# A change to a kernel

A Trainium2 kernel in raw Bass. Each change is traced through the code before it is run; then its result is given, and at the end why.

## The inputs

From the reference program:

~~~python
D_MODEL = 1024
BATCH = 1
SEQ = 2048
DEPTH = 1
A_HEADS = 4
A_DK = 128
A_DV = 128
A_QK = A_HEADS * A_DK
A_WIDTH = A_HEADS * A_DV
CHUNK = 64
B_HEADS = 8
B_KV_HEADS = 2
B_HEAD_DIM = 64
B_GROUP = B_HEADS // B_KV_HEADS
B_WIDTH = B_HEADS * B_HEAD_DIM
B_KV = B_KV_HEADS * B_HEAD_DIM
WINDOW = 128
BLOCK = 128
MIX_WIDTH = A_WIDTH + B_WIDTH
D_FF = -(-8 * D_MODEL // (3 * 256)) * 256
EPS = 1e-6
IN_SIZES = (A_QK, A_QK, A_WIDTH, A_WIDTH, B_WIDTH, B_KV, B_KV)
IN_COLS = sum(IN_SIZES)
SPLITS = tuple(int(s) for s in np.cumsum(IN_SIZES)[:-1])
kernel_name = 'hymba_hgrn2_swa_sink_alibi_block'
_drawn_inputs = setup_inputs
def setup_inputs(seed: int = 0) -> dict:
    key = jax.random.key(seed)
    ks = jax.random.split(key, 13)
    f32 = jnp.float32
    nrm = lambda k, shape, scale: jax.random.normal(k, shape, f32) * scale
    return {
        'x': jax.random.normal(ks[0], (BATCH, SEQ, D_MODEL), f32),
        'ln1_g': 1.0 + nrm(ks[1], (DEPTH, D_MODEL), 0.02),
        'w_in': nrm(ks[2], (DEPTH, D_MODEL, IN_COLS), D_MODEL ** -0.5),
        'lb_logits': nrm(ks[3], (DEPTH + 1, A_QK), 0.1),
        'hgrn_norm_g': 1.0 + nrm(ks[4], (DEPTH, A_WIDTH), 0.02),
        'attn_sinks': nrm(ks[5], (DEPTH, B_HEADS), 0.5),
        'attn_norm_g': 1.0 + nrm(ks[6], (DEPTH, B_WIDTH), 0.02),
        'w_out': nrm(ks[7], (DEPTH, MIX_WIDTH, D_MODEL), MIX_WIDTH ** -0.5),
        'ln2_g': 1.0 + nrm(ks[8], (DEPTH, D_MODEL), 0.02),
        'w_gate': nrm(ks[9], (DEPTH, D_MODEL, D_FF), D_MODEL ** -0.5),
        'w_up': nrm(ks[10], (DEPTH, D_MODEL, D_FF), D_MODEL ** -0.5),
        'w_down': nrm(ks[11], (DEPTH, D_FF, D_MODEL), D_FF ** -0.5),
        'final_g': 1.0 + nrm(ks[12], (D_MODEL,), 0.02),
    }
def setup_inputs(seed=0):
    import zlib
    import numpy as np
    out = dict(_drawn_inputs(seed))
    spreads = {}
    factors = {'lb_logits': 8.0,
     'hgrn_norm_g': 8.0,
     'attn_sinks': 3.336,
     'attn_norm_g': 4.602,
     'ln2_g': 4.975,
     'final_g': 2.888}
    for name, (base, spread) in spreads.items():
        noise = np.random.default_rng([zlib.crc32(name.encode()), seed]).standard_normal(out[name].shape)
        drawn = base * np.exp(spread * noise) if base else spread * noise
        out[name] = __import__('jax').numpy.asarray(drawn.astype(out[name].dtype))
    for name, factor in factors.items():
        out[name] = (out[name] * factor).astype(out[name].dtype)
    return out
~~~

## The kernel

This version passes the check below. Parts that the changes do not touch are left out, as marked.

~~~python
from contextlib import ExitStack
import concourse.bass as bass
from concourse import mybir
F32 = mybir.dt.float32
F32R = mybir.dt.float32r
I32 = mybir.dt.int32
ALU = mybir.AluOpType
ACT = mybir.ActivationFunctionType
AX_X = mybir.AxisListType.X
P = 128
T = 512
TB = T // P
CHUNK = 64
NCH = T // CHUNK
HEADS = 4
KV = 2
PAIRS = 4
BLOCK = 128
EPS = 1e-6
MASKED = -1e30
STEPS = PAIRS * TB
IN_GROUPS = 22
K_SLOT, V_SLOT = 0, 2
Q_SLOT = (1, 3, 8, 13)
F_SLOT = (4, 9, 14, 18)
SPLIT = 7
OUT_A = 22
A_UNITS = 4
A_KS = ((0, 1), (2, 4), (5, 6), (3, 7))
A_PLAN = {22: (0, 1), 23: (2,), 24: (4, 5), 25: (6,), 26: (7, 3)}
A_LAST = (1, 4, 6, 3)
XT_SLOT = 19
SLOTS = 27
SCORE, PROBS, P_TURN, PV = 2, 3, 4, 5
BV_TURN = 3
SWA_SUM, SWA_MUL = 21, 22
KEY_PRODUCTS, V_TURN, KEYS, UPDATE, OUTPUT, NORM_SUM, NORM_MUL = 2, 3, 3, 4, 5, 6, 7
PREP_PART = 3
FINAL_SUM, FINAL_TURN = 0, 2
def unit_made_at(slot):
    return {23: None, 24: 25, 25: 26, 26: None}.get(slot, slot + 2)
def column_of(slot):
    if slot == K_SLOT:
        return 2560
    if slot == V_SLOT:
        return 2688
    if slot in Q_SLOT:
        return 2048 + P * Q_SLOT.index(slot)
    a, part = head_part(slot)
    return (512, 0, 1024, 1536)[part] + P * a
def head_part(slot):
    for a, first in enumerate(F_SLOT):
        if 0 <= slot - first < 4:
            return a, slot - first
    return None, None
def head_at(slot, offset):
    return F_SLOT.index(slot - offset) if slot - offset in F_SLOT else None
def step_at(slot, first):
    return slot - first if 0 <= slot - first < STEPS else None
def is_first(n):
    return isinstance(n, int) and n == 0
def block_program(nc, x, ln1_g, w_in, lb_logits, hgrn_norm_g, attn_sinks, attn_norm_g, w_out, ln2_g,
                  w_gate, w_up, w_down, final_g, out):
    S, D = x.shape[1], x.shape[2]
    FF = w_gate.shape[2]
    NSB = S // T
    KD = D // P
    KF = FF // P
    CS = D // P
    assert S % T == 0 and KD == 8 and KF % 2 == 0 and TB == CS // 2
    DOWN_PARTS = [min(8, KF - k) for k in range(0, KF, 8)]
    ND = len(DOWN_PARTS)
    OUT_B = OUT_A + A_UNITS
    FFN0 = OUT_B + CS - 4
    DOWN0 = FFN0 + 2 * KF
    UNITS = DOWN0 + CS * ND
    assert DOWN_PARTS[1] == 8
    assert UNITS % 2 == 0 and DOWN0 % 2 == 0 and FFN0 % 2 == 0 and (2 * ND) % 2 == 0
    UH = UNITS // 2
    GROUPS = DOWN0
    DPARTS = CS * ND
# ... lines 82 to 89 left out
    with ExitStack() as ctx:
        def sb(name, shape, dt=F32):
            return ctx.enter_context(nc.sbuf_tensor(name, shape, dt))
        def sem(name):
            return ctx.enter_context(nc.semaphore(name))
        def sems(name, n):
            return [sem(f"{name}{i}") for i in range(n)]
        h = sb("h", [P, KD, T])
        uhi = sb("uhi", [P, KD, T], F32R)
        ulo = sb("ulo", [P, KD, T], F32R)
        raw = [sb(f"raw{i}", [P, 8, P]) for i in range(2)]
        whi = [sb(f"whi{i}", [P, 8, P], F32R) for i in range(2)]
        wlo = [sb(f"wlo{i}", [P, 8, P], F32R) for i in range(2)]
        xs = [sb(f"xs{i}", [P, D]) for i in range(2)]
        os_ = [sb(f"os{i}", [P, D]) for i in range(2)]
        kk = sb("kk", [P, 2, KV, T + BLOCK], F32R)
        vals = sb("vals", [P, TB + 1, KV * 64])
        kstz = sb("kstz", [P, TB, 2, P])
        g1row = sb("g1row", [P, D])
        state = sb("state", [P, HEADS, P])
        gu = [sb(f"gu{i}", [P, T]) for i in range(2)]
        dist = sb("dist", [P, 2 * BLOCK])
        dist0 = sb("dist0", [P, 2 * BLOCK])
        ident = sb("ident", [P, P])
        ones = sb("ones", [P, P])
        causal = sb("causal", [P, P])
        g2 = sb("g2", [P, KD]); gf = sb("gf", [P, KD])
        ga = sb("ga", [P, HEADS]); gb = sb("gb", [P, PAIRS])
        lbl = sb("lbl", [P, 2, HEADS]); lbs = sb("lbs", [P, 4, HEADS])
        f_mul = sb("f_mul", [P, HEADS]); f_add = sb("f_add", [P, HEADS])
# ... lines 120 to 129 left out
        ctx.enter_context(nc.sbuf_tensor("arena", [P, 2 * KF, T], F32))
# ... lines 131 to 134 left out
        if len(free_tiles) < 28:
            extra = ctx.enter_context(nc.sbuf_tensor("extra", [P, 28 - len(free_tiles), T], F32))
            base = nc.sbuf_base - 4 * T * (28 - len(free_tiles))
            free_tiles += [base + 4 * T * k for k in range(28 - len(free_tiles))]
        def tile(name, shape=(P, T), dt=F32):
            return nc.alloc_sbuf_tensor_at(name, list(shape), dt, offset=free_tiles.pop(0))
        forget, key, cuminv, gateq, ivT, iv, sqo = (
            tile(n) for n in ("forget", "key", "cuminv", "gateq", "ivT", "iv", "sqo"))
        kstate = forget
        amask = tile("amask", (P, TB, P))
# ... lines 145 to 160 left out
        M = [ctx.enter_context(nc.psum_tensor(f"M{i}", [P, T], F32)) for i in range(4)]
        X = [ctx.enter_context(nc.psum_tensor(f"X{i}", [P, T], F32)) for i in range(4)]
        LAST_BANKS = (X[2:4], M[2:4], M[0:2], X[0:2])
        s_par = sem("s_par")
        s_idn = sem("s_idn")
        s_ini = sem("s_ini")
# ... lines 167 to 240 left out
        s_ktr = sem("s_ktr")
        s_kz = sem("s_kz")
        s_a = sem("s_a")
        s_am = sem("s_am")
        s_upd = sem("s_upd")
        s_st = sem("s_st")
        s_scar = sem("s_scar")
        s_o = sem("s_o")
# ... lines 249 to 261 left out
        s_up = sems("s_up", 2)
        s_silu = sems("s_silu", 2)
        s_prod = sems("s_prod", 2)
        s_ahi = sems("s_ahi", 2)
        s_alo = sems("s_alo", 2)
        s_h2 = sems("s_h2", 2)
        s_h2sq = sems("s_h2sq", 2)
        s_h2acc = sems("s_h2acc", 2)
        s_fin = sems("s_fin", 2)
        s_ftr = sem("s_ftr")
        s_osa = sem("s_osa")
        s_osb = sem("s_osb")
        INI, DST = 10, 4
        block = ctx.enter_context(nc.Block())
        def wait_group_read(eng, it, slot):
            a, part = head_part(slot)
            if slot == K_SLOT:
                eng.wait_ge(s_k, it * 4 + 4)
            elif slot == V_SLOT:
                eng.wait_ge(s_bvT, it + 1)
            elif slot in Q_SLOT:
                eng.wait_ge(s_q, it * 2 * PAIRS + 2 * Q_SLOT.index(slot) + 2)
            else:
                eng.wait_ge((s_tf, s_qs, s_iv, s_gs)[part], it * HEADS + a + 1)
        def wait_unit_used(eng, it, n):
            eng.wait_ge(s_group, it * GROUPS + n - 1)
        def over_superblocks(eng, prologue, body):
            prologue()
            if NSB > 1:
                with eng.Fori(0, NSB - 1) as it:
                    body(it, False)
            body(NSB - 1, True)
# ... lines 294 to 296 left out
            def load(it, s, k, src, nb=8, dst=None):
                if not is_first(it * UH + k):
                    sp.wait_ge(s_lo[s], it * UH + k)
                sp.dma_start(raw[s][:, 0:nb, :] if dst is None else dst, src).then_inc(s_raw[s], 16)
            def load_x(it, b, dst, done):
                sp.dma_start(dst[:, :], x_t[bass.ds(it * TB + b, 1), :, :].rearrange("o p d -> (o p) d")
                             ).then_inc(done, 16)
            def load_half(it, half, b):
                if half:
                    sp.wait_ge(s_xtr, it * 2 * TB + b + 1)
                else:
                    sp.wait_ge(s_ptr0, it * 2 * TB + 2 * TB)
                sp.dma_start(xh[b], x_half[bass.ds(it * TB + b, 1), half:half + 1, :, :].rearrange("o h p d -> (o h p) d")
                             ).then_inc(s_xh[b], 16)
            def load_in(it, units):
                for n in units:
                    load(it, n % 2, n // 2, w_in_k[:, :, column_of(n):column_of(n) + P])
# ... lines 314 to 325 left out
            def prologue():
                load_in(0, (1,))
                for b in range(2, TB):
                    load_x(0, b, first_x[b], s_x0[b])
                load_in(0, range(2, SPLIT + 2))
# ... lines 331 to 360 left out
        def _(pe):
            mm, tr = nc.tensor.matmul, nc.tensor.transpose
            def product(bank, s, hi, lo, kb, first, last):
                mm(bank, whi[s][:, kb, :], hi, start=first, stop=False)
                mm(bank, whi[s][:, kb, :], lo, start=False, stop=False)
                return mm(bank, wlo[s][:, kb, :], hi, start=False, stop=last)
            def spread(bank, factors, done):
                for b in range(TB):
                    last = mm(bank[:, b * P:(b + 1) * P], factors[:, b:b + 1].broadcast_to([P, P]), ident[:, :],
                              start=True, stop=True)
                last.then_inc(done, 1)
            def sums_spread(bank, squares, done):
                mm(bank[:, :], ones[:, :], squares, start=True, stop=True).then_inc(done, 1)
            def sums(bank, squares, done):
                for b in range(TB):
                    last = mm(bank[:, b:b + 1], squares[:, b * P:(b + 1) * P], ones[:, 0:1], start=True, stop=True)
                last.then_inc(done, 1)
            def prep(it, b, tile=xs[1]):
                pe.wait_ge(s_xn, it * TB + b + 2)
                for half in range(2):
                    if not is_first(it * 2 * TB + 2 * b):
                        pe.wait_ge(s_xulo, it * 2 * TB + 2 * b - 1 + half)
                    for c in range(4):
                        k = 4 * half + c
                        last = tr(X[2 + half][:, c * P:(c + 1) * P], tile[:, k * P:(k + 1) * P], ident[:, :])
                    last.then_inc(s_ptr0, 1)
            def group(it, slot):
                if slot >= 3:
                    wait_group_read(pe, it, slot - 3)
                elif slot < 2:
                    pe.wait_ge(s_h2[slot], it * (KD // 2) + 1)
                pe.wait_ge(s_lo[slot % 2], it * UH + slot // 2 + 1)
                if slot == 0:
                    pe.wait_ge(s_xulo, it * 2 * TB + 2 * TB)
                for k in range(KD):
                    last = product(M[slot % 3][:, :], slot % 2, uhi[:, k, :], ulo[:, k, :], k,
                                   k == 0, k == KD - 1)
                last.then_inc(s_group, 1)
# ... lines 399 to 414 left out
            def v_values(it):
                pe.wait_ge(s_bvT, it + 1)
                if not is_first(it):
                    pe.wait_ge(s_rroot, it * 2)
                for b in range(TB):
                    last = tr(X[1][:, b * P:(b + 1) * P], ivT[:, b * P:(b + 1) * P], ident[:, :])
                last.then_inc(s_vtr, 1)
            def scores(it, i):
# ... lines 423 to 429 left out
                for par in range(2):
                    for part in range(2):
                        last = mm(X[0][:, par * 2 * BLOCK:(par + 1) * 2 * BLOCK],
                                  qs[p % 2][par][:, b * P:(b + 1) * P],
                                  kk[:, part, p // 2, b * P:b * P + 2 * BLOCK], start=(part == 0), stop=(part == 1))
                last.then_inc(s_score, 1)
            def p_turn(it, i):
                pe.wait_ge(s_prob, it * STEPS + i + 1)
                if i:
                    pe.wait_ge(s_pT, it * STEPS + i)
                else:
                    pe.wait_ge(s_vals, it + 1)
                for n in range(4):
                    last = tr(X[1][:, n * P:(n + 1) * P], pr[i % 2][:, n * P:(n + 1) * P], ident[:, :])
                last.then_inc(s_ptr, 1)
            def pv(it, i):
                p, b = divmod(i, TB)
                g = p // 2
                pe.wait_ge(s_pT, it * STEPS + i + 1)
                if b == 0 and p:
                    pe.wait_ge(s_oT, it * PAIRS + p)
                for par in range(2):
                    for kb in range(2):
                        last = mm(M[3][64 * par:64 * par + 64, b * P:(b + 1) * P],
                                  vals[:, b + kb, 64 * g:64 * g + 64],
                                  pT[i % 2][:, (2 * par + kb) * P:(2 * par + kb + 1) * P],
                                  start=(kb == 0), stop=(kb == 1))
                last.then_inc(s_pv, 1)
            def iv_turn(it, a):
                pe.wait_ge(s_iv, it * HEADS + a + 1)
                if a:
                    pe.wait_ge(s_ya, it * HEADS + a)
                else:
                    pe.wait_ge(s_osb, it * TB + 1)
                for b in range(TB):
                    last = tr(X[3][:, b * P:(b + 1) * P], ivT[:, b * P:(b + 1) * P], ident[:, :])
                last.then_inc(s_ivtr, 1)
            def keys(it, a):
                pe.wait_ge(s_key, it * HEADS + a + 1)
                pe.wait_ge(s_qdec, it * HEADS + a + 1)
                if a:
                    pe.wait_ge(s_y1, it * HEADS + a)
                else:
                    pe.wait_ge(s_osa, it * TB + 1)
                for b in range(TB):
                    last = mm(X[2][:, b * P:(b + 1) * P], key[:, b * P:(b + 1) * P],
                              qdec[a % 2][:, b * P:(b + 1) * P], start=True, stop=True)
                last.then_inc(s_a, 1)
            def key_turn(it, a):
                pe.wait_ge(s_kst, it * HEADS + a + 1)
                pe.wait_ge(s_ivt, it * HEADS + a + 1)
                for b in range(TB):
                    last = tr(X[3][:, b * P:(b + 1) * P], kstate[:, b * P:(b + 1) * P], ident[:, :])
                last.then_inc(s_ktr, 1)
            def update(it, a):
                pe.wait_ge(s_kz, it * 2 * HEADS + 2 * a + 2)
                pe.wait_ge(s_am, it * HEADS + a + 1)
                for half in range(2):
                    for n in range(4):
                        b, c = divmod(4 * half + n, 2)
                        last = mm(X[2 + half][:, n * P:(n + 1) * P], kstz[:, b, c, :], iv[:, b * P:(b + 1) * P],
                                  start=True, stop=True)
                    last.then_inc(s_upd, 1)
            def output(it, a):
                pe.wait_ge(s_st, it * NCH * HEADS + NCH * a + 4)
                for b in range(TB):
                    mm(X[2][:, b * P:(b + 1) * P], iv[:, b * P:(b + 1) * P], amask[:, b, :],
                       start=(b == 0), stop=False, skip_group_check=True)
                for n in range(NCH):
                    if n > 4:
                        pe.wait_ge(s_st, it * NCH * HEADS + NCH * a + n)
                    before = state[:, a, :] if n == 0 else st[(n - 1) // 4][:, (n - 1) % 4, :]
                    last = mm(X[2][:, n * CHUNK:(n + 1) * CHUNK], before,
                              qdec[a % 2][:, n * CHUNK:(n + 1) * CHUNK],
                              start=False, stop=(n == NCH - 1), skip_group_check=True)
                last.then_inc(s_o, 1)
            def head_sum(it, a):
                pe.wait_ge(s_sq, it * HEADS + a + 1)
                pe.wait_ge(s_st, it * NCH * HEADS + NCH * a + NCH)
                sums(X[3], sqo, s_asum)
            def head_mul(it, a):
                pe.wait_ge(s_arr, it * HEADS + a + 1)
                spread(X[3], hrnrm, s_amul)
            def x_turn(it, j):
                half, b = divmod(j, TB)
                pe.wait_ge(s_xh[b], it * 32 + 16 * half + 16)
                if j:
                    pe.wait_ge(s_xT, it * 2 * TB + j)
                else:
                    pe.wait_ge(s_bias, it * STEPS + STEPS)
                for c in range(4):
                    last = tr(X[0][:, c * P:(c + 1) * P], xh[b][:, c * P:(c + 1) * P], ident[:, :])
                last.then_inc(s_xtr, 1)
            def final_sum(it):
                for half in range(2):
                    pe.wait_ge(s_h2acc[half], it * (KD // 2) + KD // 2 + 1)
                sums(X[1], sacc, s_nsum)
            def final_turn(it, b, banks):
                for s in s_fin:
                    pe.wait_ge(s, it * (KD // 2) + KD // 2)
                for half, bank in enumerate(banks):
                    for c in range(4):
                        last = tr(bank[:, c * P:(c + 1) * P], h[:, 4 * half + c, b * P:(b + 1) * P],
                                  ident[:, :])
                    last.then_inc(s_ftr, 1)
# ... lines 535 to 578 left out
            def out_b(it):
                for c, bank in zip(range(4, CS), (1, 2, 3, 0)):
                    n = OUT_B + c - 4
                    if bank == 1:
                        pe.wait_ge(s_yb, it * PAIRS + PAIRS)
                    if bank == 0:
                        pe.wait_ge(s_xT, it * 2 * TB + 2 * TB)
                    pe.wait_ge(s_lo[n % 2], it * UH + n // 2 + 1)
                    for k in range(KD):
                        last = product(X[bank][:, :], n % 2, yhi[:, k, :], ylo[:, k, :], k, k == 0, k == KD - 1)
                    last.then_inc(s_group, 1)
            def ffn_group(it, jj, n):
                pe.wait_ge(s_lo[n % 2], it * UH + FFN0 // 2 + 2 * jj + n // 2 + 1)
                for k in range(KD):
                    if is_first(jj) and n == 0:
                        pe.wait_ge(s_ulo, it * KD + k + 1)
                    last = product(M[n][:, :], n % 2, uhi[:, k, :], ulo[:, k, :], k, k == 0, k == KD - 1)
                last.then_inc(s_group, 1)
# ... lines 597 to 633 left out
            def prologue():
                pe.wait_ge(s_idn, 3)
                for b in range(TB):
                    prep(0, b, first_x[b])
                pe.wait_ge(s_ini, INI)
                slots(0, 0, SPLIT)
            over_superblocks(pe, prologue, body)
        @block.scalar
        def _(act):
            A = nc.scalar.activation
# ... lines 644 to 646 left out
            def make_hi(it, s, k, nb=8):
                act.wait_ge(s_raw[s], it * (UH * 16) + k * 16 + 16)
                A(whi[s][:, 0:nb, :], raw[s][:, 0:nb, :], ACT.Copy).then_inc(s_hi[s], 1)
            def prep(it, b, src=xs[0], dump=xdump):
                if is_first(it):
                    act.wait_ge(s_x0[b], 16)
                else:
                    act.wait_ge(s_x, (it - 1) * (TB * 16) + b * 16 + 16)
                if not is_first(it * TB + b):
                    act.wait_ge(s_xr, it * TB + b)
                A(dump[:, :], src[:, :], ACT.Square, accum_out=xss[:, :]).then_inc(s_xss, 1)
                act.wait_ge(s_xss, it * TB + b + 1)
                A(xnrm[:, :], xss[:, :], ACT.Sqrt, scale=1.0 / D, bias=epst[:, 0:1]).then_inc(s_xroot, 1)
            def first_hi(b):
                for half in range(2):
                    act.wait_ge(s_ptr0, 2 * b + half + 1)
                    A(uhi[:, 4 * half:4 * half + 4, b * P:(b + 1) * P],
                      X[2 + half][:, :].rearrange("p (c t) -> p c t", c=4), ACT.Copy).then_inc(s_xuhi, 1)
            def head_group(it, a, part, bank):
                if part == 0:
# ... lines 667 to 673 left out
                if part == 2:
                    if a:
                        act.wait_ge(s_ivtr, it * HEADS + a)
                    A(ivT[:, :], bank, ACT.Copy).then_inc(s_iv, 1)
                if part == 3:
                    if a >= 2:
                        act.wait_ge(s_yalo, it * HEADS + a - 1)
                    A(gate[a % 2][:, :], bank, ACT.Tanh, scale=0.5).then_inc(s_tg, 1)
            def iv_turn(it, a):
                act.wait_ge(s_ivtr, it * HEADS + a + 1)
                if a:
                    act.wait_ge(s_o, it * HEADS + a)
                A(iv[:, :], X[3][:, :], ACT.Copy).then_inc(s_ivt, 1)
            def key_turn(it, a):
                act.wait_ge(s_ktr, it * HEADS + a + 1)
                if a:
                    act.wait_ge(s_upd, it * 2 * HEADS + 2 * a)
                for c in range(2):
                    r = slice(64 * c, 64 * c + 64)
                    A(kstz[r, :, c, :], X[3][r, :].rearrange("p (b k) -> p b k", b=TB),
                      ACT.Copy).then_inc(s_kz, 1)
            def output(it, a):
                act.wait_ge(s_o, it * HEADS + a + 1)
                if a:
                    act.wait_ge(s_asum, it * HEADS + a)
                A(sqo[:, :], X[2][:, :], ACT.Square).then_inc(s_sq, 1)
            def head_sum(it, a):
                act.wait_ge(s_asum, it * HEADS + a + 1)
                if a:
                    act.wait_ge(s_arr, it * HEADS + a)
                A(hnrm[:, :], X[3][:, 0:TB], ACT.Sqrt, scale=1.0 / P, bias=epst[:, 0:1]).then_inc(s_aroot, 1)
            def head_mul(it, a):
                act.wait_ge(s_ya, it * HEADS + a + 1)
                A(yhi[:, a, :], gate[a % 2][:, :], ACT.Copy).then_inc(s_yahi, 1)
            def scores(it, i):
                w = i % 2
                act.wait_ge(s_nms, it * STEPS + i + 1)
                if i:
                    act.wait_ge(s_den, it * STEPS + i)
                for par in range(2):
                    half = pr[w][:, par * 256:(par + 1) * 256]
                    A(half, half, ACT.Exp, scale=0.125, bias=nm[:, w, par:par + 1],
                      accum_out=rs[:, w, par:par + 1])
                A(es[:, :], nms[:, :], ACT.Exp).then_inc(s_exp, 1)
            def p_turn(it, i):
                act.wait_ge(s_ptr, it * STEPS + i + 1)
                if i >= 2:
                    act.wait_ge(s_pv, it * STEPS + i - 1)
                A(pT[i % 2][:, :], X[1][:, :], ACT.Copy).then_inc(s_pT, 1)
            def pv(it, i):
                if i % TB == TB - 1:
                    p = i // TB
                    act.wait_ge(s_oT, it * PAIRS + p + 1)
                    if p >= 2:
                        act.wait_ge(s_oacc, it * (PAIRS - 1) + p - 1)
                    A(sqs[min(p, 1)][:, :], oT[p][:, :], ACT.Square).then_inc(s_osq, 1)
            def swa_hi(it, p):
                act.wait_ge(s_yb, it * PAIRS + p + 1)
                A(yhi[:, HEADS + p, :], oT[p][:, :], ACT.Copy).then_inc(s_ybhi, 1)
            def x_turn(it, j):
                half, b = divmod(j, TB)
                act.wait_ge(s_xtr, it * 2 * TB + j + 1)
                A(h[:, 4 * half:4 * half + 4, b * P:(b + 1) * P],
                  X[0][:, :].rearrange("p (c t) -> p c t", c=4), ACT.Copy).then_inc(s_xT, 1)
            def final_sum(it):
                act.wait_ge(s_nsum, it * 2 + 2)
                act.wait_ge(s_rroot, it * 2 + 1)
                A(nrm[:, :], X[1][:, 0:TB], ACT.Sqrt, scale=1.0 / D, bias=epst[:, 0:1]).then_inc(s_root, 1)
            def final_turn(it, b, banks):
                act.wait_ge(s_rroot, it * 2 + 2)
                act.wait_ge(s_ftr, it * 2 * TB + 2 * b + 1)
                act.wait_ge(s_out[b % 2], it * 32 + 16 * (b // 2) + 16)
                A(os_[b % 2][:, 0:D // 2], banks[0][:, :], ACT.Copy, scale=rnrm[:, b:b + 1]).then_inc(s_osa, 1)
            def store(it, b):
                act.wait_ge(s_osa, it * TB + b + 2)
                act.wait_ge(s_osb, it * TB + b + 2)
                act.dma_start(out_t[bass.ds(it * TB + b, 1), :, :].rearrange("o p d -> (o p) d"),
                              os_[b % 2][:, :]).then_inc(s_out[b % 2], 16)
            def slots(it, first, end, former=None):
                for slot in range(first, end):
# ... lines 754 to 763 left out
                    if slot == V_SLOT:
                        A(ivT[:, :], bank, ACT.Copy).then_inc(s_bvT, 1)
                    if slot == BV_TURN:
                        act.wait_ge(s_vtr, it + 1)
                        act.wait_ge(s_vcar, it + 1)
                        A(vals[:, 1:TB + 1, :], X[1][:, :].rearrange("p (b k) -> p b k", b=TB),
                          ACT.Copy).then_inc(s_vals, 1)
                    if slot == K_SLOT:
                        act.wait_ge(s_kcar, it + 1)
                        for g in range(KV):
                            rows = slice(64 * g, 64 * g + 64)
                            for half in (rows, slice(64 - 64 * g, 128 - 64 * g)):
                                A(kk[half, 0, g, BLOCK:BLOCK + T], bank[rows, :], ACT.Copy).then_inc(s_khi, 1)
                    if slot in Q_SLOT:
                        p = Q_SLOT.index(slot)
# ... lines 779 to 815 left out
            def out_b(it):
                wait_unit_used(act, it, OUT_B + 1)
                make_hi(it, (OUT_B + 1) % 2, (OUT_B + 1) // 2)
                for c in range(CS):
# ... lines 820 to 823 left out
                    act.wait_ge(s_h, it * KD + c + 1)
                    A(uhi[:, c, :], h[:, c, :], ACT.Copy, scale=g2[:, c:c + 1]).then_inc(s_uhi, 1)
                    if c >= 2:
                        act.wait_ge(s_hacc, it * KD + c - 1)
                    A(sqs[c % 2][:, :], h[:, c, :], ACT.Square).then_inc(s_hsq, 1)
            def ffn_hi(it, jj, m):
                act.wait_ge(s_group, it * GROUPS + FFN0 + 4 * jj + m + 1)
                make_hi(it, m % 2, 2 * jj + (FFN0 + 2 + m) // 2)
            def silu(it, jj, j):
                act.wait_ge(s_gate[j], it * (KF // 2) + jj + 1)
                A(gu[j][:, :], gu[j][:, :], ACT.Silu).then_inc(s_silu[j], 1)
            def down_his(it, cc, units):
                for m in units:
                    act.wait_ge(s_dpart, it * DPARTS + cc * (2 * ND) + m - 1)
                    make_hi(it, m % 2, cc * ND + DOWN0 // 2 + m // 2, DOWN_PARTS[m % ND])
# ... lines 839 to 874 left out
            def prologue():
# ... lines 876 to 883 left out
                first_hi(TB - 1)
                act.wait_ge(s_ini, INI)
                act.wait_ge(s_ini2, 3)
                A(lbs[:, 0:2, :], lbs[:, 2:4, :], ACT.Exp).then_inc(s_ini3, 1)
# ... lines 888 to 890 left out
        def _(dve):
            V = nc.vector
# ... lines 893 to 913 left out
            def make_lo(it, s, k, nb=8):
                dve.wait_ge(s_hi[s], it * UH + k + 1)
                V.tensor_tensor(wlo[s][:, 0:nb, :], raw[s][:, 0:nb, :], whi[s][:, 0:nb, :].bitcast(F32),
                                ALU.subtract).then_inc(s_lo[s], 1)
            def prep(it, b, src=xs[0], dst=xs[1]):
                dve.wait_ge(s_xroot, it * TB + b + 1)
                if not is_first(it * TB + b):
                    dve.wait_ge(s_xn, it * TB + b + 1)
                V.reciprocal(xrn[:, :], xnrm[:, :]).then_inc(s_xr, 1)
                dve.wait_ge(s_xr, it * TB + b + 1)
                V.scalar_tensor_tensor(out=dst[:, :], in0=src[:, :], scalar=xrn[:, 0:1], in1=g1row[:, :],
                                       op0=ALU.mult, op1=ALU.mult).then_inc(s_xn, 1)
            def prep_split(it, b):
                columns = bass.ds(b * P, P)
                for half in range(2):
                    n = it * 2 * TB + 2 * b + half + 1
                    uh, ul = (u[:, 4 * half:4 * half + 4, columns] for u in (uhi, ulo))
                    xT = X[2 + half][:, :].rearrange("p (c t) -> p c t", c=4)
                    dve.wait_ge(s_ptr0, n)
                    if not is_first(it):
                        V.tensor_scalar(uh, xT, 1.0, None, ALU.mult).then_inc(s_xuhi, 1)
                    dve.wait_ge(s_xuhi, n)
                    V.tensor_tensor(ul, xT, uh.bitcast(F32), ALU.subtract).then_inc(s_xulo, 1)
            def denominators(it, i):
                w = i % 2
                dve.wait_ge(s_exp, it * STEPS + i + 1)
                V.tensor_tensor(den[:, :], rs[:, w, :], es[:, :], ALU.add).then_inc(s_den, 1)
                dve.wait_ge(s_den, it * STEPS + i + 1)
                if i:
                    dve.wait_ge(s_prob, it * STEPS + i)
                V.reciprocal(rd[:, :], den[:, :]).then_inc(s_rd, 1)
            def scores(it, i):
# ... lines 946 to 953 left out
                for par in range(2):
                    slope = 2.0 ** -(2 * p + par + 1)
                    half = slice(par * 256, (par + 1) * 256)
                    last = V.scalar_tensor_tensor(out=pr[w][:, half], in0=d[:, :], scalar=8.0 * slope,
                                                  in1=X[0][:, half], op0=ALU.mult, op1=ALU.add)
# ... lines 959 to 968 left out
            def head_group(it, a, part, bank):
                n = it * HEADS + a
                w = a % 2
                if part == 0:
# ... lines 973 to 976 left out
                    if a >= 2:
                        dve.wait_ge(s_kst, n - 1)
                    for c in range(NCH):
                        r = slice(c * CHUNK, (c + 1) * CHUNK)
                        last = V.tensor_tensor_scan(cum[w][:, r], forget[:, r], ones[:, 0:CHUNK], 1.0, ALU.mult, ALU.mult)
                    last.then_inc(s_cum, 1)
                if part == 1:
# ... lines 984 to 991 left out
                if part in (1, 2):
                    half = slice((part - 1) * (T // 2), part * (T // 2))
                    dve.wait_ge(s_cum, n + 1)
                    if a:
                        dve.wait_ge(s_key, n)
                    V.reciprocal(cuminv[:, half], cum[w][:, half]).then_inc(s_inv, 1)
                if part == 3:
                    dve.wait_ge(s_tg, n + 1)
                    V.scalar_tensor_tensor(out=gate[w][:, :], in0=gate[w][:, :], scalar=1.0, in1=bank,
                                           op0=ALU.add, op1=ALU.mult).then_inc(s_gs, 1)
            def keys(it, a):
                n = it * HEADS + a
                dve.wait_ge(s_a, n + 1)
                if a:
                    dve.wait_ge(s_o, n)
                V.tensor_tensor(amask[:, :, :].bitcast(I32),
                                X[2][:, :].rearrange("p (b c) -> p b c", b=TB).bitcast(I32),
                                causal[:, :].bitcast(I32).rearrange("p (o c) -> p o c", o=1)
                                .broadcast_to([P, TB, P]), ALU.bitwise_and).then_inc(s_am, 1)
            def update(it, a):
                n = it * HEADS + a
                s0 = it * (NCH * HEADS) + NCH * a
                if a:
                    dve.wait_ge(s_scar, n)
                    dve.wait_ge(s_o, n)
                for c in range(NCH):
                    if c % 4 == 0:
                        dve.wait_ge(s_upd, it * 2 * HEADS + 2 * a + c // 4 + 1)
                    before = state[:, a, :] if c == 0 else st[(c - 1) // 4][:, (c - 1) % 4, :]
                    if c:
                        dve.wait_ge(s_st, s0 + c)
                    last_token = (c + 1) * CHUNK - 1
                    V.scalar_tensor_tensor(out=st[c // 4][:, c % 4, :], in0=before,
                                           scalar=cum[a % 2][:, last_token:last_token + 1],
                                           in1=X[2 + c // 4][:, (c % 4) * P:(c % 4 + 1) * P],
                                           op0=ALU.mult, op1=ALU.add).then_inc(s_st, 1)
            def output(it, a):
                n = it * HEADS + a
                dve.wait_ge(s_sq, n + 1)
                dve.wait_ge(s_gs, n + 1)
                V.scalar_tensor_tensor(out=gate[a % 2][:, :], in0=X[2][:, :], scalar=ga[:, a:a + 1],
                                       in1=gate[a % 2][:, :], op0=ALU.mult, op1=ALU.mult).then_inc(s_y1, 1)
            def head_sum(it, a):
                n = it * HEADS + a
                dve.wait_ge(s_aroot, n + 1)
                if a:
                    dve.wait_ge(s_amul, n)
                V.reciprocal(hrnrm[:, :], hnrm[:, :]).then_inc(s_arr, 1)
            def head_mul(it, a):
                n = it * HEADS + a
                dve.wait_ge(s_amul, n + 1)
                dve.wait_ge(s_y1, n + 1)
                V.tensor_tensor(gate[a % 2][:, :], gate[a % 2][:, :], X[3][:, :], ALU.mult).then_inc(s_ya, 1)
            def head_lo(it, a):
                dve.wait_ge(s_yahi, it * HEADS + a + 1)
                V.tensor_tensor(ylo[:, a, :], gate[a % 2][:, :], yhi[:, a, :].bitcast(F32),
                                ALU.subtract).then_inc(s_yalo, 1)
            def swa_mul(it, p):
                dve.wait_ge(s_osq, it * PAIRS + p + 1)
                V.scalar_tensor_tensor(out=oT[p][:, :], in0=oT[p][:, :], scalar=gb[:, p:p + 1],
                                       in1=X[1][:, :], op0=ALU.mult, op1=ALU.mult).then_inc(s_yb, 1)
            def swa_lo(it, p):
                dve.wait_ge(s_ybhi, it * PAIRS + p + 1)
                V.tensor_tensor(ylo[:, HEADS + p, :], oT[p][:, :], yhi[:, HEADS + p, :].bitcast(F32),
                                ALU.subtract).then_inc(s_yblo, 1)
            def final_sum(it):
                dve.wait_ge(s_root, it * 2 + 2)
                V.reciprocal(rnrm[:, :], nrm[:, :]).then_inc(s_rroot, 1)
            def final_turn(it, b, banks):
                dve.wait_ge(s_rroot, it * 2 + 2)
                dve.wait_ge(s_ftr, it * 2 * TB + 2 * b + 2)
                dve.wait_ge(s_out[b % 2], it * 32 + 16 * (b // 2) + 16)
                V.tensor_scalar(os_[b % 2][:, D // 2:D], banks[1][:, :], rnrm[:, b:b + 1], None,
                                ALU.mult).then_inc(s_osb, 1)
            def slots(it, first, end, former=None):
                for slot in range(first, end):
# ... lines 1068 to 1086 left out
                    if slot in Q_SLOT:
                        p = Q_SLOT.index(slot)
                        dve.wait_ge(s_qhi, it * PAIRS + p + 1)
                        for par in range(2):
                            rows, others = slice(64 * par, 64 * par + 64), slice(64 - 64 * par, 128 - 64 * par)
                            V.tensor_tensor(qs[p % 2][par][others, :], bank[rows, :],
                                            qs[p % 2][par][rows, :].bitcast(F32), ALU.subtract).then_inc(s_q, 1)
                    i = step_at(slot, SCORE)
                    if i is not None:
# ... lines 1096 to 1142 left out
            def u_lo(it, c):
                dve.wait_ge(s_uhi, it * KD + c + 1)
                V.scalar_tensor_tensor(out=ulo[:, c, :], in0=h[:, c, :], scalar=g2[:, c:c + 1],
                                       in1=uhi[:, c, :].bitcast(F32), op0=ALU.mult,
                                       op1=ALU.subtract).then_inc(s_ulo, 1)
            def ffn_lo(it, jj, m):
                dve.wait_ge(s_group, it * GROUPS + FFN0 + 4 * jj + m + 1)
                make_lo(it, m % 2, 2 * jj + (FFN0 + 2 + m) // 2)
            def read_gate(it, jj, j):
                if not is_first(jj):
                    dve.wait_ge(s_alo[j], it * (KF // 2) + jj)
                V.tensor_tensor(gu[j][:, :], M[2 * j][:, :], factors, ALU.mult).then_inc(s_gate[j], 1)
# ... lines 1155 to 1167 left out
            def down_los(it, cc, units):
                for m in units:
                    dve.wait_ge(s_dpart, it * DPARTS + cc * (2 * ND) + m - 1)
                    make_lo(it, m % 2, cc * ND + DOWN0 // 2 + m // 2, DOWN_PARTS[m % ND])
                    if (m - 1) % ND == 0:
                        add_block(it, cc, (m - 1) // ND - 1)
            def add_block(it, cc, half):
                c = cc * 2 + half
                hc = h[:, bass.ds(c, 1), :]
                V.tensor_tensor(hc, hc, M[half][:, :].rearrange("p (o t) -> p o t", o=1),
                                ALU.add).then_inc(s_h2[half], 1)
                dve.wait_ge(s_h2[half], it * (KD // 2) + cc + 2)
                dve.wait_ge(s_h2acc[half], it * (KD // 2) + cc + 1)
                V.tensor_tensor(sqs[half][:, :].rearrange("p (o t) -> p o t", o=1), hc, hc,
                                ALU.mult).then_inc(s_h2sq[half], 1)
                dve.wait_ge(s_h2sq[half], it * (KD // 2) + cc + 1)
                V.tensor_scalar(hc, hc, gf[:, bass.ds(c, 1)], None, ALU.mult).then_inc(s_fin[half], 1)
# ... lines 1185 to 1222 left out
            def prologue():
                for b in range(TB):
                    prep(0, b, first_x[b], first_x[b])
                    if b:
                        prep_split(0, b - 1)
                    if b < 2:
                        make_lo(0, b, 0)
                prep_split(0, TB - 1)
                dve.wait_ge(s_ini, INI)
                dve.wait_ge(s_dst, DST)
                parameters()
                slots(0, 0, SPLIT)
# ... lines 1235 to 1237 left out
        def _(pool):
            G = nc.gpsimd
            for s in s_h2acc:
                pool.sem_inc(s, 1)
            G.memset(ident[:, :], 0.0).then_inc(s_idn, 1)
            G.memset(epst[:, :], EPS).then_inc(s_idn, 1)
            pool.wait_ge(s_idn, 2)
            G.affine_select(out=ident[:, :], in_=ident[:, :], compare_op=ALU.not_equal, fill=1.0, base=0,
                            pattern=[[-1, P]], channel_multiplier=1).then_inc(s_idn, 1)
            G.memset(ones[:, :], 1.0).then_inc(s_ini, 1)
            G.memset(kk[:, :, :, :].bitcast(F32), 0.0).then_inc(s_ini, 1)
            G.memset(vals[:, :, :], 0.0).then_inc(s_ini, 1)
            G.memset(kstz[:, :, :, :], 0.0).then_inc(s_ini, 1)
            G.memset(state[:, :, :], 0.0).then_inc(s_ini, 1)
            G.memset(causal[:, :], -1.0).then_inc(s_ini, 1)
            G.iota(dist[:, :].bitcast(I32), [[1, 2 * BLOCK]], base=-BLOCK, channel_multiplier=-1).then_inc(s_ini, 1)
            pool.wait_ge(s_ini, 7)
            G.affine_select(out=causal[:, :], in_=causal[:, :], compare_op=ALU.is_ge, fill=0.0, base=0,
                            pattern=[[1, P]], channel_multiplier=-1).then_inc(s_ini, 1)
            G.tensor_copy(dist0[:, :], dist[:, :].bitcast(I32)).then_inc(s_ini, 1)
            pool.wait_ge(s_ini, 9)
            G.memset(causal[0:CHUNK, CHUNK:P], 0.0).then_inc(s_ini, 1)
            G.affine_select(out=dist0[:, :], in_=dist0[:, :], compare_op=ALU.is_ge, fill=MASKED, base=BLOCK,
                            pattern=[[-1, 2 * BLOCK]], channel_multiplier=1).then_inc(s_dst, 1)
            pool.wait_ge(s_dst, 1)
            G.affine_select(out=dist[:, :], in_=dist0[:, :], compare_op=ALU.is_ge, fill=MASKED, base=-1,
                            pattern=[[1, 2 * BLOCK]], channel_multiplier=-1).then_inc(s_dst, 1)
            pool.wait_ge(s_dst, 2)
            G.tensor_copy(dist0[:, BLOCK:2 * BLOCK], dist[:, BLOCK:2 * BLOCK]).then_inc(s_dst, 1)
            G.memset(dist0[:, 0:BLOCK], MASKED).then_inc(s_dst, 1)
            pool.wait_ge(s_dst, 4)
            pool.wait_ge(s_ini, 10)
            def copy(out, in_):
                return G.tensor_tensor(out, in_, ones[:, 0:1].broadcast_to(list(in_.shape)), ALU.mult)
            keys_all = kk[:, :, :, :].rearrange("p r g t -> p (r g) t")
            def key_steps(it, a):
                n = it * HEADS + a
                pool.wait_ge(s_f, n + 1)
                if a:
                    pool.wait_ge(s_a, n)
                G.tensor_tensor(key[:, :], ones[:, 0:1].broadcast_to([P, T]), forget[:, :],
                                ALU.subtract).then_inc(s_key0, 1)
                pool.wait_ge(s_key0, n + 1)
                pool.wait_ge(s_inv, 2 * n + 2)
                G.tensor_tensor(key[:, :], key[:, :], cuminv[:, :], ALU.mult).then_inc(s_key, 1)
                pool.wait_ge(s_key, n + 1)
                ends = cum[a % 2][:, :].rearrange("p (c t) -> p c t", c=NCH)[:, :, CHUNK - 1:CHUNK]
                G.tensor_tensor(kstate[:, :].rearrange("p (c t) -> p c t", c=NCH),
                                key[:, :].rearrange("p (c t) -> p c t", c=NCH),
                                ends.broadcast_to([P, NCH, CHUNK]), ALU.mult).then_inc(s_kst, 1)
            def normalise(it, i):
                pool.wait_ge(s_rd, it * STEPS + i + 1)
                halves = pr[i % 2][:, :].rearrange("p (h k) -> p h k", h=2)
                G.tensor_tensor(halves, halves, rd[:, :].rearrange("p (h o) -> p h o", o=1)
                                .broadcast_to([P, 2, 2 * BLOCK]), ALU.mult).then_inc(s_prob, 1)
                if i == (PAIRS - 1) * TB + 1:
                    pool.wait_ge(s_bias, it * STEPS + i)
                    copy(dist0[:, :], dist[:, :]).then_inc(s_dist, 1)
            def carry_state(it, a):
                n = it * HEADS + a
                pool.wait_ge(s_o, n + 1)
                pool.wait_ge(s_st, it * (NCH * HEADS) + NCH * (a + 1))
                copy(state[:, a, :], st[1][:, 3, :]).then_inc(s_scar, 1)
            def slots(it, first, end):
                for slot in range(first, end):
                    if slot == 0:
                        if not is_first(it):
                            pool.wait_ge(s_score, it * STEPS)
                        copy(keys_all[:, :, 0:BLOCK], keys_all[:, :, T:T + BLOCK].bitcast(F32)).then_inc(s_kcar, 1)
                        if not is_first(it):
                            pool.wait_ge(s_pv, it * STEPS)
                        copy(vals[:, 0, :], vals[:, TB, :]).then_inc(s_vcar, 1)
                    i = step_at(slot, PROBS)
# ... lines 1311 to 1317 left out
                    if i is not None and i % TB == TB - 1 and i >= TB:
                        p = i // TB
                        pool.wait_ge(s_osq, it * PAIRS + p + 1)
                        if p >= 2:
                            pool.wait_ge(s_oacc, it * (PAIRS - 1) + p - 1)
                        G.tensor_tensor(sqs[0][:, :], sqs[0][:, :], sqs[1][:, :], ALU.add).then_inc(s_oacc, 1)
            acc = sacc[:, 0:T]
            def body(it, final):
                slots(it, SPLIT, SLOTS)
                for c in range(KD):
                    pool.wait_ge(s_hsq, it * KD + c + 1)
                    if c == 0:
                        pool.wait_ge(s_out[0], it * 32 + 16)
                        copy(acc, sqs[0][:, :]).then_inc(s_hacc, 1)
                    else:
                        pool.wait_ge(s_hacc, it * KD + c)
                        G.tensor_tensor(acc, acc, sqs[c % 2][:, :], ALU.add).then_inc(s_hacc, 1)
                for c in range(KD):
                    pool.wait_ge(s_h2sq[c % 2], it * (KD // 2) + c // 2 + 1)
                    if c == 0:
                        pool.wait_ge(s_nsum, it * 2 + 1)
                        copy(acc, sqs[0][:, :]).then_inc(s_h2acc[0], 1)
                    else:
                        pool.wait_ge(s_h2acc[(c - 1) % 2], it * (KD // 2) + (c - 1) // 2 + 2)
                        G.tensor_tensor(acc, acc, sqs[c % 2][:, :], ALU.add).then_inc(s_h2acc[c % 2], 1)
                if not final:
                    slots(it + 1, 0, SPLIT)
            over_superblocks(pool, lambda: slots(0, 0, SPLIT), body)
_INS = ['x', 'ln1_g', 'w_in', 'lb_logits', 'hgrn_norm_g', 'attn_sinks', 'attn_norm_g', 'w_out', 'ln2_g', 'w_gate',
        'w_up', 'w_down', 'final_g']
def kernel(**inputs):
# ... lines 1349 to 1354 left out
    for name in _INS:
        a = _np.ascontiguousarray(inputs[name])
        arrays[f"in_{name}_dram"] = a
        args.append(nc.dram_tensor(f"in_{name}_dram", a.shape, _mybir.dt.from_np(a.dtype), kind="ExternalInput").ap())
    shape = inputs["x"].shape
    args.append(nc.dram_tensor("out_0_dram", shape, _mybir.dt.float32, kind="ExternalOutput").ap())
# ... lines 1361 to 1364 left out
~~~

## The check

Each version is built for the chip and then run in the instruction-level simulator with its race detector on. The run must end, and the outputs must be finite and agree with the reference within bounds. A version can fail by a data race, a semaphore race, a deadlock, NaN or inf, wrong values, a read of memory that it has not written, or a refusal by the build. The simulator fills memory that was never written with NaN and refuses most reads of bytes that still belong to an earlier tile.

## Change 1, to the kernel above

~~~diff
--- before.py
+++ after.py
@@ -104,7 +104,7 @@
         os_ = [sb(f"os{i}", [P, D]) for i in range(2)]
         kk = sb("kk", [P, 2, KV, T + BLOCK], F32R)
         vals = sb("vals", [P, TB + 1, KV * 64])
-        kstz = sb("kstz", [P, TB, 2, P])
+        kst = sb("kst", [P, TB, P])
         g1row = sb("g1row", [P, D])
         state = sb("state", [P, HEADS, P])
         gu = [sb(f"gu{i}", [P, T]) for i in range(2)]
@@ -271,7 +271,7 @@
         s_ftr = sem("s_ftr")
         s_osa = sem("s_osa")
         s_osb = sem("s_osb")
-        INI, DST = 10, 4
+        INI, DST = 9, 4
         block = ctx.enter_context(nc.Block())
         def wait_group_read(eng, it, slot):
             a, part = head_part(slot)
@@ -482,22 +482,20 @@
                     last = tr(X[3][:, b * P:(b + 1) * P], kstate[:, b * P:(b + 1) * P], ident[:, :])
                 last.then_inc(s_ktr, 1)
             def update(it, a):
-                pe.wait_ge(s_kz, it * 2 * HEADS + 2 * a + 2)
+                pe.wait_ge(s_kz, it * HEADS + a + 1)
                 pe.wait_ge(s_am, it * HEADS + a + 1)
-                for half in range(2):
-                    for n in range(4):
-                        b, c = divmod(4 * half + n, 2)
-                        last = mm(X[2 + half][:, n * P:(n + 1) * P], kstz[:, b, c, :], iv[:, b * P:(b + 1) * P],
+                for b in range(TB):
+                    for c in range(2):
+                        rows = slice(CHUNK * c, CHUNK * c + CHUNK)
+                        last = mm(X[2 + c][:, b * P:(b + 1) * P], kst[rows, b, :], iv[rows, b * P:(b + 1) * P],
                                   start=True, stop=True)
-                    last.then_inc(s_upd, 1)
+                last.then_inc(s_upd, 1)
             def output(it, a):
-                pe.wait_ge(s_st, it * NCH * HEADS + NCH * a + 4)
+                pe.wait_ge(s_st, it * NCH * HEADS + NCH * a + NCH - 1)
                 for b in range(TB):
                     mm(X[2][:, b * P:(b + 1) * P], iv[:, b * P:(b + 1) * P], amask[:, b, :],
                        start=(b == 0), stop=False, skip_group_check=True)
                 for n in range(NCH):
-                    if n > 4:
-                        pe.wait_ge(s_st, it * NCH * HEADS + NCH * a + n)
                     before = state[:, a, :] if n == 0 else st[(n - 1) // 4][:, (n - 1) % 4, :]
                     last = mm(X[2][:, n * CHUNK:(n + 1) * CHUNK], before,
                               qdec[a % 2][:, n * CHUNK:(n + 1) * CHUNK],
@@ -687,11 +685,8 @@
             def key_turn(it, a):
                 act.wait_ge(s_ktr, it * HEADS + a + 1)
                 if a:
-                    act.wait_ge(s_upd, it * 2 * HEADS + 2 * a)
-                for c in range(2):
-                    r = slice(64 * c, 64 * c + 64)
-                    A(kstz[r, :, c, :], X[3][r, :].rearrange("p (b k) -> p b k", b=TB),
-                      ACT.Copy).then_inc(s_kz, 1)
+                    act.wait_ge(s_upd, it * HEADS + a)
+                A(kst[:, :, :], X[3][:, :].rearrange("p (b k) -> p b k", b=TB), ACT.Copy).then_inc(s_kz, 1)
             def output(it, a):
                 act.wait_ge(s_o, it * HEADS + a + 1)
                 if a:
@@ -1014,16 +1009,15 @@
                 if a:
                     dve.wait_ge(s_scar, n)
                     dve.wait_ge(s_o, n)
+                dve.wait_ge(s_upd, n + 1)
                 for c in range(NCH):
-                    if c % 4 == 0:
-                        dve.wait_ge(s_upd, it * 2 * HEADS + 2 * a + c // 4 + 1)
                     before = state[:, a, :] if c == 0 else st[(c - 1) // 4][:, (c - 1) % 4, :]
                     if c:
                         dve.wait_ge(s_st, s0 + c)
                     last_token = (c + 1) * CHUNK - 1
                     V.scalar_tensor_tensor(out=st[c // 4][:, c % 4, :], in0=before,
                                            scalar=cum[a % 2][:, last_token:last_token + 1],
-                                           in1=X[2 + c // 4][:, (c % 4) * P:(c % 4 + 1) * P],
+                                           in1=X[2 + c % 2][:, (c // 2) * P:(c // 2 + 1) * P],
                                            op0=ALU.mult, op1=ALU.add).then_inc(s_st, 1)
             def output(it, a):
                 n = it * HEADS + a
@@ -1247,15 +1241,14 @@
             G.memset(ones[:, :], 1.0).then_inc(s_ini, 1)
             G.memset(kk[:, :, :, :].bitcast(F32), 0.0).then_inc(s_ini, 1)
             G.memset(vals[:, :, :], 0.0).then_inc(s_ini, 1)
-            G.memset(kstz[:, :, :, :], 0.0).then_inc(s_ini, 1)
             G.memset(state[:, :, :], 0.0).then_inc(s_ini, 1)
             G.memset(causal[:, :], -1.0).then_inc(s_ini, 1)
             G.iota(dist[:, :].bitcast(I32), [[1, 2 * BLOCK]], base=-BLOCK, channel_multiplier=-1).then_inc(s_ini, 1)
-            pool.wait_ge(s_ini, 7)
+            pool.wait_ge(s_ini, 6)
             G.affine_select(out=causal[:, :], in_=causal[:, :], compare_op=ALU.is_ge, fill=0.0, base=0,
                             pattern=[[1, P]], channel_multiplier=-1).then_inc(s_ini, 1)
             G.tensor_copy(dist0[:, :], dist[:, :].bitcast(I32)).then_inc(s_ini, 1)
-            pool.wait_ge(s_ini, 9)
+            pool.wait_ge(s_ini, 8)
             G.memset(causal[0:CHUNK, CHUNK:P], 0.0).then_inc(s_ini, 1)
             G.affine_select(out=dist0[:, :], in_=dist0[:, :], compare_op=ALU.is_ge, fill=MASKED, base=BLOCK,
                             pattern=[[-1, 2 * BLOCK]], channel_multiplier=1).then_inc(s_dst, 1)
@@ -1266,7 +1259,7 @@
             G.tensor_copy(dist0[:, BLOCK:2 * BLOCK], dist[:, BLOCK:2 * BLOCK]).then_inc(s_dst, 1)
             G.memset(dist0[:, 0:BLOCK], MASKED).then_inc(s_dst, 1)
             pool.wait_ge(s_dst, 4)
-            pool.wait_ge(s_ini, 10)
+            pool.wait_ge(s_ini, 9)
             def copy(out, in_):
                 return G.tensor_tensor(out, in_, ones[:, 0:1].broadcast_to(list(in_.shape)), ALU.mult)
             keys_all = kk[:, :, :, :].rearrange("p r g t -> p (r g) t")
~~~

### Trace

1. The hunks, in order.
 - Buffers: `kstz` [P, TB, 2, P] becomes `kst` [P, TB, P], fp32.
 - `INI` goes from 10 to 9.
 - PE `update`: the `s_kz` target becomes `it * HEADS + a + 1`. The matmuls take 64 partitions of `kst` and `iv`, and chunk parity c selects bank X[2 + c]. There is one `s_upd` increment per head.
 - PE `output`: one wait, `s_st` at base + NCH - 1; the waits inside the loop go.
 - ACT `key_turn`: one copy of X[3] into `kst`, one `s_kz` increment, and an `s_upd` target of `it * HEADS + a`.
 - DVE `update`: one `s_upd` wait at n + 1; in1 comes from X[2 + c % 2], column block c // 2.
 - Pool: the `kstz` memset goes, and the `s_ini` waits become 6, 8 and 9.

2. Buffer size and the new name. `kstz` took 4*2*128*4 = 4096 bytes per partition; `kst` takes 2048, so space shrinks. The printed uses of the old name are all replaced. `s_kst` and `kstate` are different names and are untouched.

3. Who writes `kst` before the first read? The zero padding used to come from the memset plus half-partition copies. Now `A(kst[:, :, :], X[3][:, :].rearrange(...), ACT.Copy)` fills all 128 partitions, 4 blocks and 128 columns. PE reads only after `pe.wait_ge(s_kz, it * HEADS + a + 1)`. For it=0, a=0 the target is 1, met by that copy alone. For a=3 it is 4, and for it=1, a=0 it is 5. No byte is read unwritten, and the zeros are no longer needed, because the contraction covers only the chunk's own 64 tokens.

4. Overwriting `kst`. Before head a>0, ACT waits for `s_upd` at it*4 + a. At a=1, it=0 the target is 1, the end of head 0's update. For a=0 of a later superblock that wait is absent. Could the copy overtake update(it-1, 3)? ACT's `output(it-1, 3)` has already waited for `s_o`, and PE produced that after the update's matmuls. `s_ktr` for the new head is later still on PE, and the Trainium skill's TensorE page states that matmuls complete in program order. The overwrite is ordered.

5. Is a 64-partition matmul legal? c=0 has `rows` 0:64 in both `kst` and `iv`; c=1 has 64:128 in both. Both operands start at 0 or at 64, which are permitted row-tile starts, and they agree with each other. The output has 128 partitions from 0 and 128 fp32 columns, 512 bytes inside one 2 KiB bank. Both operands are fp32 as before.

6. Do the two row tiles collide in PSUM? The Trainium skill's PSUM page warns that different row tiles must not access one bank at the same time, and TensorE queue order does not prevent it. The issue order is (b0,c0) X[2], (b0,c1) X[3], (b1,c0) X[2], up to (b3,c1) X[3]. Tile 0 writes only X[2] and tile 64 writes only X[3], so no bank is shared.
 The neighbours on PE also matter. `keys` wrote X[2] with full height, and `s_am` shows that DVE has read it. `key_turn` wrote X[3], and `s_kz` shows that ACT has read that. After the update, `output` into X[2] and `head_sum` into X[3] come behind `s_st`, itself behind `s_upd`. Every full-height write is separated by a completed consumer.

7. Does `start=True` four times per bank destroy anything? It clears status bits, not data. Each b has its own 128 columns and nothing accumulates, so the earlier products stay readable.

8. Is one `s_upd` enough? `last` is (b3,c1) in X[3], and seven matmuls precede it, including those of the other tile. Completion is in program order, so the increment covers all eight. DVE waits for n + 1: 1 for the first head, 3 for it=0, a=2, and 4*it + 4 for the last. Counts match one increment per head.

9. Do the values match? Token chunk 2b + c lies in partitions 64c to 64c+63 of block b, since `key_turn` puts the 128 tokens of block b on partitions. PE writes its product to X[2 + c], columns b*P. DVE chunk 0 reads X[2] block 0, chunk 1 X[3] block 0, chunk 5 X[3] block 2 and chunk 7 X[3] block 3. Each is the matching chunk. in1 remains the instruction's only PSUM tensor.

10. Can `output` overwrite X[2] while DVE still reads it? Formerly chunks 0 to 3 used X[2], so a target of 4 sufficed. Now chunks 0, 2, 4 and 6 use X[2]. The new target is base + 7, and the chain `dve.wait_ge(s_st, s0 + c)` makes the seventh increment mean that chunks 0 to 6 are finished. Only chunk 7 may remain, reading X[3], a different bank.
 The removed waits guarded `before`: n=7 reads st[1][:, 2, :], written by chunk 6, the seventh increment. n=5 needs chunk 4. All are covered. Chunk 7 writes st[1][:, 3, :], which `output` does not read.

11. X[3] afterwards: `head_sum` keeps its wait for base + NCH = 8, so chunk 7's read is over. `carry_state` also waits for `NCH * (a + 1)`. Both totals still hold, as `s_st` keeps eight increments per head.

12. Can the longer wait cause a cycle? PE `output` waits for DVE chunks 0 to 6. Those need `s_upd` of the same head, which PE issued earlier, and, for a>0, `s_scar` and `s_o` of the previous head. `carry_state` needs the previous head's `s_o` and complete `s_st`. Nothing needs the present `output`. The slot bodies that interleave these calls are partly left out; the printed offsets place UPDATE at 4 and OUTPUT at 5.

13. Initial counts. Pool increments `s_ini` for ones, kk, vals, state, causal and iota: 6, matching the first wait. `affine_select` and `tensor_copy` make 8, matching the second. The causal corner memset makes 9, matching `INI` and the last wait. PE, ACT and DVE print their waits with `INI`. Each Pool wait demands every increment issued so far, so no early subset can satisfy it.

14. Left-out lines could mention `s_kz`, `s_upd` or `kstz`; the printed ones are consistent. The riskiest access is PE's write to X[2] in `output` while DVE finishes its state chain. It is closed by `pe.wait_ge(s_st, it * NCH * HEADS + NCH * a + NCH - 1)`. Next is the pair of row tiles, closed by `X[2 + c]`. No fault was found, and a pass is forecast.

Verdict before the run: it passes the check (chance of passing: 91 in 100).

### Result

The version passed the check. It also gave the right result on a Trainium2 chip.

## Why change 1 passed

A near version deadlocked:

~~~text
DeadlockException: Deadlock detected!
simulate(): machine quiescent with 40 timeline(s) still parked — deadlock:
  core 0 I-135: parked on SemWait { wait: SyncWait { sync_type: semaphore, id: 118, ant_name: Some("s_lo0"), wait_mode: sem_ge_reg, wait_value: None, wait_reg: Some("SP_tmp_132") }, receive_overhead_ns: 0 }
  core 0 I-4514: parked on SemWait { wait: SyncWait { sync_type: semaphore, id: 153, ant_name: Some("s_nms"), wait_mode: sem_ge_reg, wait_value: None, wait_reg: Some("Activation_tmp_4511") }, receive_overhead_ns: 4 }
[cut]
~~~

From that version to this one:

~~~diff
--- before.py
+++ after.py
@@ -998,5 +998,4 @@
                 n = it * HEADS + a
                 dve.wait_ge(s_a, n + 1)
-                dve.wait_ge(s_upd, n + 1)
                 if a:
                     dve.wait_ge(s_o, n)
@@ -1011,4 +1010,5 @@
                     dve.wait_ge(s_scar, n)
                     dve.wait_ge(s_o, n)
+                dve.wait_ge(s_upd, n + 1)
                 for c in range(NCH):
                     before = state[:, a, :] if c == 0 else st[(c - 1) // 4][:, (c - 1) % 4, :]
~~~

The change leaves one `s_upd` increment per head in place of two, raised on the last of eight matmuls in PE `update`, and DVE needs it before its state chain reads X[2] and X[3]. The near version shows that it matters where that wait stands.

Before its matmuls, PE `update` does `pe.wait_ge(s_am, it * HEADS + a + 1)`. `s_am` is raised by the mask instruction in DVE `keys`. So `keys` must finish before `update` can start. Here `keys` waits only for `s_a` and, for a>0, `s_o`; `dve.wait_ge(s_upd, n + 1)` stands in DVE `update`, after `s_am` has been raised.

The near version had the same wait in `keys`, ahead of the mask. For the first head DVE waits for `s_upd` of 1, PE will not issue the products before `s_am` is 1, and `s_am` needs DVE to pass: a cycle on every schedule. The printed part of the message shows only waits on `s_lo0` (SP) and `s_nms` (Activation) and does not name the pair. The first fits a stopped DVE, since `s_lo0` is raised by DVE's `make_lo`; the lines that raise `s_nms` are left out. The rule is the code's own wait order.

The bank choice `X[2 + c]` also matters: the PSUM page forbids two row tiles in one bank at once, and each tile has its own.

The trace in hindsight. The forecast was right. Steps 6, 8 and 10 decided it: separate banks for the two row tiles, one increment covering all eight matmuls, and seven `s_st` increments before PE overwrites X[2]. Step 12 looked for a cycle behind the longer `s_st` wait and followed it to `s_upd`, but left out PE's `s_am` wait, the link the near version turns into a deadlock; the printed `keys` closes it. Steps 12 and 14 lean on slot bodies that are partly left out, and the run settles that doubt. The chip run also gave the right result with the two row tiles, supporting step 6 there.

To carry over. When a wait is merged or moved between two routines of one engine, check that the producer it waits for does not itself wait for something that engine signals later, as `update` does with `s_am`.
